# A change to a kernel

A Trainium2 kernel in Tile. Each change is traced through the code before it is run; then its result is given, and at the end why.

## The inputs

From the reference program:

~~~python
D_MODEL = 2048
BATCH = 1
SEQ = 256
DEPTH = 1
SB_HEADS = 8
SB_HEAD_DIM = 128
SB_WIDTH = SB_HEADS * SB_HEAD_DIM
SB_BLOCK = 128
SSD_D_INNER = 2048
SSD_HEAD_DIM = 64
SSD_HEADS = SSD_D_INNER // SSD_HEAD_DIM
SSD_GROUPS = 8
SSD_HEADS_PER_GROUP = SSD_HEADS // SSD_GROUPS
SSD_STATE = 128
SSD_CONV = 4
SSD_CHUNK = 256
SSD_CONV_CH = SSD_D_INNER + 2 * SSD_GROUPS * SSD_STATE
MEM_LEN = 256
MEM_HEADS = 4
MEM_HEAD_DIM = 256
MEM_WIDTH = MEM_HEADS * MEM_HEAD_DIM
N_BRANCHES = 3
NORM_EPS = 1e-6
IN_SPLITS = (SB_WIDTH, SB_WIDTH, SB_WIDTH, SB_WIDTH,
             SSD_D_INNER, SSD_CONV_CH, SSD_HEADS,
             MEM_WIDTH, MEM_WIDTH,
             N_BRANCHES * D_MODEL)
IN_WIDTH = sum(IN_SPLITS)
kernel_name = 'hybrid_stickbreak_ssd_memory_gated'
_drawn_inputs = setup_inputs
def setup_inputs(seed: int = 0) -> dict:
    key = jax.random.key(seed)
    ks = jax.random.split(key, 20)
    def dense(k, fan_in, fan_out):
        return jax.random.normal(k, (DEPTH, fan_in, fan_out), jnp.float32) * fan_in ** -0.5
    def gain(k, dim):
        return 1.0 + 0.02 * jax.random.normal(k, (DEPTH, dim), jnp.float32)
    dt0 = jnp.exp(jax.random.uniform(ks[8], (DEPTH, SSD_HEADS), jnp.float32,
                                     float(np.log(1e-3)), float(np.log(1e-1))))
    dt_bias = dt0 + jnp.log(-jnp.expm1(-dt0))
    a_log = jnp.log(jax.random.uniform(ks[9], (DEPTH, SSD_HEADS), jnp.float32, 1.0, 16.0))
    return {
        'x': jax.random.normal(ks[0], (BATCH, SEQ, D_MODEL), jnp.float32),
        'mem': jax.random.normal(ks[1], (BATCH, MEM_LEN, D_MODEL), jnp.float32),
        'norm_w': gain(ks[2], D_MODEL),
        'mem_norm_w': gain(ks[3], D_MODEL),
        'w_in': dense(ks[4], D_MODEL, IN_WIDTH),
        'b_gate': 0.01 * jax.random.normal(ks[5], (DEPTH, N_BRANCHES * D_MODEL), jnp.float32),
        'conv_w': jax.random.normal(ks[6], (DEPTH, SSD_CONV, SSD_CONV_CH), jnp.float32) * SSD_CONV ** -0.5,
        'conv_b': 0.01 * jax.random.normal(ks[7], (DEPTH, SSD_CONV_CH), jnp.float32),
        'dt_bias': dt_bias,
        'a_log': a_log,
        'd_skip': 1.0 + 0.1 * jax.random.normal(ks[10], (DEPTH, SSD_HEADS), jnp.float32),
        'ssd_norm_w': gain(ks[11], SSD_D_INNER),
        'w_mem_kv': dense(ks[12], D_MODEL, 2 * MEM_WIDTH),
        'w_branch_sb': dense(ks[13], SB_WIDTH, D_MODEL),
        'w_branch_ssd': dense(ks[14], SSD_D_INNER, D_MODEL),
        'w_branch_mem': dense(ks[15], MEM_WIDTH, D_MODEL),
        'w_out': dense(ks[16], D_MODEL, D_MODEL),
        'final_norm_w': 1.0 + 0.02 * jax.random.normal(ks[17], (D_MODEL,), jnp.float32),
    }
def setup_inputs(seed=0):
    import zlib
    import numpy as np
    out = dict(_drawn_inputs(seed))
    spreads = {}
    factors = {'norm_w': 3.555,
     'mem_norm_w': 8.0,
     'b_gate': 26.698,
     'conv_b': 58.076,
     'ssd_norm_w': 48.512,
     'final_norm_w': 8.01,
     'd_skip': 8.0}
    for name, (base, spread) in spreads.items():
        noise = np.random.default_rng([zlib.crc32(name.encode()), seed]).standard_normal(out[name].shape)
        drawn = base * np.exp(spread * noise) if base else spread * noise
        out[name] = __import__('jax').numpy.asarray(drawn.astype(out[name].dtype))
    for name, factor in factors.items():
        out[name] = (out[name] * factor).astype(out[name].dtype)
    return out
~~~

## The kernel

This version passes the check below.

~~~python
import heapq
from collections import deque
from contextlib import ExitStack
import concourse.bass as bass
import concourse.tile as tile
from concourse import mybir
from concourse.masks import make_identity
from concourse._compat import with_exitstack
F32 = mybir.dt.float32
F32R = mybir.dt.float32r
AF = mybir.ActivationFunctionType
ALU = mybir.AluOpType
AX = mybir.AxisListType
P = 128
D = 2048
T = 256
NKT = D // P
GW = 512
KC = 2
KCC = 4
EPS = 1e-6
RAWB = 4
LATE = 3
WARM = 8
LATE_C = 2
NEG = -1.0e30
SB_HEADS = 8
MEM_HEADS = 4
SSD_GROUPS = 8
SSD_HEADS = 32
C_SBQ, C_SBK, C_SBV, C_SBZ = 0, 1024, 2048, 3072
C_SSDZ, C_XBC, C_DT = 4096, 6144, 10240
C_MEMQ, C_MEMZ, C_GATE = 10272, 11296, 12320
@with_exitstack
def trunk_kernel(
    ctx: ExitStack,
    tc: tile.TileContext,
    x, mem, x_cols, mem_cols, w_cols, w_in, b_gate, dt_bias, a_log,
    d_skip, w_mem_kv, w_branch_sb, w_branch_ssd, w_branch_mem,
    w_out, final_norm_w, out,
):
    nc = tc.nc
    const = ctx.enter_context(tc.tile_pool(name="const", bufs=1))
    big = ctx.enter_context(tc.tile_pool(name="big", bufs=16))
    stage = ctx.enter_context(tc.tile_pool(name="stage", bufs=3))
    tmp = ctx.enter_context(tc.tile_pool(name="tmp", bufs=2))
    sm = ctx.enter_context(tc.tile_pool(name="sm", bufs=4))
    dram = ctx.enter_context(tc.tile_pool(name="dram", bufs=1, space=bass.MemoryType.DRAM))
    psA = ctx.enter_context(tc.tile_pool(name="psA", bufs=2, space=bass.MemoryType.PSUM))
    psB = ctx.enter_context(tc.tile_pool(name="psB", bufs=4, space=bass.MemoryType.PSUM))
    cnt = [0]
    def nm(s):
        cnt[0] += 1
        return f"{s}_{cnt[0]}"
    def slot(shape, dt=F32, n="slot"):
        return big.tile(shape, dt, tag="slot", name=nm(n))
    def t4(shape, n="t4"):
        return tmp.tile(shape, F32, tag="t4", name=nm(n), bufs=2)
    def ta(shape, n):
        return tmp.tile(shape, F32, tag="ta", name=nm(n), bufs=4)
    def tb(shape, n, dt=F32):
        return tmp.tile(shape, dt, tag="tb", name=nm(n), bufs=4)
    def tq(shape, n):
        return tmp.tile(shape, F32, tag="tq", name=nm(n), bufs=2)
    def small(shape, n="small"):
        return sm.tile(shape, F32, tag="small", name=nm(n), bufs=12)
    def small2(shape, n):
        return tmp.tile(shape, F32, tag="cu", name=nm(n), bufs=2)
    def bank(shape, n="bank"):
        return psB.tile(shape, F32, tag="bank", name=nm(n))
    ctx.enter_context(tc.manual_schedule())
    wcols = const.tile([P, 192], F32, name="wcols")
    normw, ssdw, convb = wcols[:, 0:16], wcols[:, 16:32], wcols[:, 32:64]
    convw = wcols[:, 64:192].rearrange("p (j i) -> p j i", i=32)
    ones = const.tile([P, P], F32, name="ones")
    nc.gpsimd.memset(ones, 1.0)
    ident = const.tile([P, P], F32, name="ident")
    make_identity(nc, ident)
    mhalf = const.tile([P, 2], F32, name="mhalf")
    nc.gpsimd.memset(mhalf, -0.5)
    warm = bank([P, P], "warm")
    def keep_warm(n):
        for _ in range(n):
            nc.tensor.matmul(warm, ones, ones, start=True, stop=True)
    keep_warm(WARM)
    tri = const.tile([P, P], F32, name="tri")
    nc.gpsimd.affine_select(out=tri, in_=ones, compare_op=ALU.is_ge, fill=0.0,
                            base=0, pattern=[[1, P]], channel_multiplier=-1)
    smask = const.tile([P, P], F32, name="smask")
    past = const.tile([P, P], F32, name="past")
    nc.gpsimd.memset(past, 0.0)
    nc.gpsimd.affine_select(out=smask, in_=past, compare_op=ALU.is_gt, fill=NEG, base=0,
                            pattern=[[1, P]], channel_multiplier=-1)
    nc.gpsimd.affine_select(out=past, in_=ones, compare_op=ALU.is_ge, fill=0.0, base=0,
                            pattern=[[1, P]], channel_multiplier=-1)
    drow = const.tile([P, SSD_HEADS], F32, name="drow")
    rs_mem = const.tile([P, 2], F32, name="rs_mem")
    rs_x = const.tile([P, 2], F32, name="rs_x")
    rbc_m = const.tile([P, T], F32, name="rbc_m")
    rbc_x = const.tile([P, T], F32, name="rbc_x")
    dts = const.tile([P, 2, SSD_HEADS], F32, name="dts")
    nac = const.tile([P, 2, SSD_HEADS], F32, name="nac")
    edge = const.tile([P, 2, SSD_HEADS], F32, name="edge")
    def rsqrt_mean(dst, ss, n, k):
        m = small([P, k], "ms")
        nc.gpsimd.tensor_scalar(m, ss, 1.0 / n, EPS, ALU.mult, ALU.add)
        nc.gpsimd.tensor_tensor(dst, m, mhalf[:, 0:k], ALU.pow)
    def split(*parts):
        for hi, _, src, scale in parts:
            nc.scalar.activation(hi, src, AF.Copy, **({} if scale is None else {"scale": scale}))
        for hi, lo, src, scale in parts:
            h32 = hi.bitcast(F32)
            if scale is None:
                nc.vector.tensor_tensor(lo, src, h32, ALU.subtract)
            else:
                nc.vector.scalar_tensor_tensor(lo, src, scale, h32, ALU.mult, ALU.subtract)
    class Cols:
        def __init__(self, nk, n):
            self.hl = [slot([P, 4, 2, T], F32R, n) for _ in range(nk // 4)]
        def at(self, kt, n=None):
            s = self.hl[kt // 4]
            k = kt % 4 if n is None else slice(kt % 4, kt % 4 + n)
            return s[:, k, 0], s[:, k, 1]
        def both(self, kt):
            return self.hl[kt // 4][:, kt % 4]
    lanes = [deque(), deque()]
    late = []
    now = [0]
    def defer(fn, chunks=LATE):
        cnt[0] += 1
        heapq.heappush(late, (now[0] + chunks, cnt[0], fn))
    def advance(lane):
        while lane:
            try:
                next(lane[0])
                return
            except StopIteration:
                lane.popleft()
    def pump():
        now[0] += 1
        while late and late[0][0] <= now[0]:
            heapq.heappop(late)[2]()
        advance(lanes[now[0] % 2])
    def finish():
        while lanes[0] or lanes[1]:
            for lane in lanes:
                advance(lane)
    def drain():
        while lanes[0] or lanes[1] or late:
            pump()
    def silu(a, chunks=LATE):
        defer(lambda: nc.scalar.activation(a, a, AF.Silu), chunks)
    def load_chunk(w, c0, width, k0, kc):
        raw = stage.tile([P, kc, width], F32, tag="raw", name=nm("raw"), bufs=RAWB)
        nc.sync.dma_start(
            raw, w[k0 * P:(k0 + kc) * P, c0:c0 + width].rearrange("(k p) n -> p k n", p=P))
        return raw
    def gemm_cols(lhs, nk, w, c0, evac):
        acc = psA.tile([P, 2, 2, T], F32, tag="acc", name=nm("acc"), bufs=2)
        for k0 in range(0, nk, KCC):
            raw = load_chunk(w, c0, 2 * P, k0, KCC)
            wh = stage.tile([P, KCC, 2 * P], F32R, tag="wh", name=nm("wh"))
            wl = stage.tile([P, KCC, 2 * P], F32R, tag="wl", name=nm("wl"))
            split((wh, wl, raw, None))
            for kt in range(k0, k0 + KCC):
                first, last = kt == 0, kt == nk - 1
                for b in range(2):
                    nc.tensor.matmul(acc[:, b], wh[:, kt - k0, b * P:(b + 1) * P],
                                     lhs.both(kt), start=first, stop=False,
                                     skip_group_check=True)
                for b in range(2):
                    nc.tensor.matmul(acc[:, b, 1], wl[:, kt - k0, b * P:(b + 1) * P],
                                     lhs.at(kt)[0], start=False, stop=last,
                                     skip_group_check=True)
            pump()
        defer(lambda: evac(acc), LATE_C)
    def fold(dst, acc):
        nc.scalar.activation(dst, acc[:, :, 1], AF.Copy)
        nc.vector.tensor_tensor(dst, acc[:, :, 0], dst, ALU.add)
    def gemm(lhs, nk, w, c0, evac, along=None, sizes=None):
        acc2 = psA.tile([P, 2, GW], F32, tag="acc", name=nm("acc"), bufs=2)
        acc = [acc2[:, 0], acc2[:, 1]]
        k0 = 0
        for kc in sizes or [KC] * (nk // KC):
            raw = load_chunk(w, c0, GW, k0, kc)
            wh = stage.tile([P, kc, GW], F32R, tag="wh", name=nm("wh"))
            wl = stage.tile([P, kc, GW], F32R, tag="wl", name=nm("wl"))
            split((wh, wl, raw, None))
            if along is not None:
                along(k0)
            for j in range(kc):
                kt = k0 + j
                lh, ll = lhs.at(kt)
                first, last = kt == 0, kt == nk - 1
                for t in range(2):
                    a = acc[t]
                    tt = slice(t * P, (t + 1) * P)
                    nc.tensor.matmul(a, lh[:, tt], wh[:, j], start=first, stop=False)
                    nc.tensor.matmul(a, lh[:, tt], wl[:, j], start=False, stop=False)
                    nc.tensor.matmul(a, ll[:, tt], wh[:, j], start=False, stop=last)
            k0 += kc
            pump()
        defer(lambda: evac(acc))
    def to_cols(dst, b0):
        def evac(acc):
            fold(dst[:, b0:b0 + 2], acc)
        return evac
    def to_split_cols(dst, b0, scale=None):
        def evac(acc):
            u = tmp.tile([P, 2, T], F32, tag="cu", name=nm("u"), bufs=2)
            fold(u, acc)
            if scale is not None:
                nc.vector.tensor_tensor(u, u, scale.unsqueeze(1).to_broadcast([P, 2, T]),
                                        ALU.mult)
            defer(lambda: split((*dst.at(b0, 2), u, None)), 1)
        return evac
    def to_split_rows(hi, lo, c0, scales):
        def evac(acc):
            split(*[(hi[:, t, c0:c0 + GW], lo[:, t, c0:c0 + GW], acc[t], scales[:, t:t + 1])
                    for t in range(2)])
        return evac
    def to_rows(dst, c0):
        def evac(acc):
            for t in range(2):
                nc.scalar.activation(dst[:, t, c0:c0 + GW], acc[t], AF.Copy)
        return evac
    def load_cols(src, n):
        raw = [slot([P, 8, T], F32, n) for _ in range(2)]
        def part(k0, k1):
            nc.sync.dma_start(raw[k0 // 8][:, k0 % 8:(k1 - 1) % 8 + 1],
                              src[:, k0 * T:k1 * T].rearrange("p (k t) -> p k t", t=T))
        return raw, part
    def split_cols(raw, dst, w, k0):
        split(*[(*dst.at(k), raw[k // 8][:, k % 8], w[:, k:k + 1]) for k in (k0, k0 + 1)])
    def load_rows(src, q):
        r = t4([P, 2, GW], "rows")
        nc.scalar.dma_start(
            r, src[:, q * GW:(q + 1) * GW].rearrange("(t p) n -> p t n", p=P))
        return r
    def squares(r, ss, q):
        for t in range(2):
            nc.scalar.activation(r[:, t], r[:, t], AF.Square, accum_out=ss[:, t, q:q + 1])
    def scale_steps(rs, rbc, ss):
        ms = small([P, 2], "ms")
        nc.vector.tensor_reduce(ms, ss, AX.X, ALU.add)
        nc.vector.tensor_scalar(ms, ms, 1.0 / D, EPS, ALU.mult, ALU.add)
        nc.gpsimd.tensor_tensor(rs, ms, mhalf, ALU.pow)
        yield
        dg = tq([P, 2, P], "dg")
        for t in range(2):
            nc.vector.tensor_scalar(dg[:, t], ident, rs[:, t:t + 1], None, ALU.mult)
        yield
        pb = bank([P, T], "rbc")
        nc.tensor.matmul(pb, ones, dg.rearrange("p t k -> p (t k)"), start=True, stop=True)
        yield
        nc.vector.tensor_copy(rbc, pb)
        yield
    memT = Cols(NKT, "memT")
    hT = Cols(NKT, "hT")
    mraw, mload = load_cols(mem_cols[:, NKT:], "mraw")
    xraw, xload = load_cols(x_cols, "xraw")
    ss_m = const.tile([P, 2, 4], F32, name="ss_m")
    ss_x = const.tile([P, 2, 4], F32, name="ss_x")
    kT = Cols(8, "kT")
    vh = slot([P, 2, 1024], F32R, "vh")
    vl = slot([P, 2, 1024], F32R, "vl")
    def along0(k0):
        if k0 == 0:
            split((*memT.at(0), mem0, memw[:, 0:1]))
            mload(1, 2)
        elif k0 < 4:
            split((*memT.at(k0), mraw[0][:, k0], memw[:, k0:k0 + 1]))
            mload(k0 + 1, k0 + (3 if k0 == 3 else 2))
        else:
            split_cols(mraw, memT, memw, k0)
            if k0 < 14:
                mload(k0 + 2, k0 + 4)
        if k0 == 6:
            nc.sync.dma_start(wcols, w_cols)
            nc.sync.dma_start(drow, d_skip.partition_broadcast(P))
        if k0 >= 8:
            q = k0 // 2 - 4
            r = load_rows(mem, q)
            defer(lambda: squares(r, ss_m, q), 2)
    def along1(k0):
        if k0 < 8:
            q = k0 // 2
            r = load_rows(x, q)
            defer(lambda: squares(r, ss_x, q), 2)
            if q == 3:
                defer(lambda: scale_x(scale_steps(rs_x, rbc_x, ss_x)), 3)
        xload(k0, k0 + 2)
    x_ready = []
    def scale_x(steps):
        for _ in steps:
            defer(lambda: scale_x(steps), 1)
            return
        for k in range(0, NKT, 2):
            defer(lambda k=k: scale_pair(k), 3 * k // 4)
    def scale_pair(k):
        part = xraw[k // 8][:, k % 8:k % 8 + 2]
        nc.vector.tensor_tensor(part, part, rbc_x.unsqueeze(1).to_broadcast([P, 2, T]),
                                ALU.mult)
        split_cols(xraw, hT, normw, k)
        x_ready.append(k)
    head = tb([P, NKT + T], "head")
    memw, mem0 = head[:, 0:NKT], head[:, NKT:]
    nc.scalar.dma_start(head, mem_cols[:, 0:NKT + T])
    nc.scalar.preload_act_table_set("silu_and_others")
    def later(acc):
        lanes[0].append(scale_steps(rs_mem, rbc_m, ss_m))
        defer(lambda: to_split_rows(vh, vl, 0, rs_mem)(acc), 4)
    gemm(memT, NKT, w_mem_kv, 1024, later, along=along0,
         sizes=[1] * 4 + [2] * 6)
    gemm(memT, NKT, w_mem_kv, 1024 + GW, to_split_rows(vh, vl, GW, rs_mem), along=along1)
    for g in range(4):
        gemm_cols(memT, NKT, w_mem_kv, 2 * g * P, to_split_cols(kT, 2 * g, rbc_m))
    finish()
    assert len(x_ready) == NKT // 2
    acT = dram.tile([SSD_HEADS, T], F32, name="acT")
    def dt_steps():
        w = t4([P, 10, 2, SSD_HEADS], "dtw")
        xv, ab, den, r, z, po, adt = (w[:, i] for i in range(7))
        av, dtb, arow, fold = w[:, 7, 0], w[:, 8, 0], w[:, 8, 1], w[0:64, 9, 0]
        nc.scalar.dma_start(dtb, dt_bias.partition_broadcast(P))
        nc.scalar.dma_start(arow, a_log.partition_broadcast(P))
        nc.gpsimd.tensor_tensor(fold, ident[0:64, 0:32], ident[0:64, 32:64], ALU.add)
        acc = bank([64, T], "dtp")
        for kt in range(NKT):
            for i, part in enumerate(hT.at(kt)):
                nc.tensor.matmul(acc, wd2[:, kt].rearrange("p a b -> p (a b)"), part,
                                 start=(kt + i == 0), stop=(kt == NKT - 1 and i == 1))
            if kt % 4 == 3:
                yield
        dT = tq([64, T], "dT")
        nc.vector.tensor_copy(dT, acc)
        yield
        acc = bank([P, 2, SSD_HEADS], "dtr")
        for t in range(2):
            nc.tensor.matmul(acc[:, t], dT[:, t * P:(t + 1) * P], fold, start=True, stop=True)
        yield
        nc.vector.tensor_tensor(xv, acc, dtb.unsqueeze(1).to_broadcast([P, 2, SSD_HEADS]),
                                ALU.add)
        nc.scalar.activation(ab, xv, AF.Abs)
        nc.scalar.activation(ab, ab, AF.Exp, scale=-1.0)
        nc.scalar.activation(av, arow, AF.Exp)
        yield
        nc.vector.tensor_scalar(den, ab, 2.0, None, ALU.add)
        nc.vector.reciprocal(r, den)
        nc.vector.tensor_tensor(r, r, ab, ALU.mult)
        nc.vector.tensor_tensor(z, r, r, ALU.mult)
        nc.vector.tensor_scalar(po, z, 2.0 / 19.0, 2.0 / 17.0, ALU.mult, ALU.add)
        for k in range(15, 0, -2):
            nc.vector.tensor_tensor(po, po, z, ALU.mult)
            nc.vector.tensor_scalar(po, po, 2.0 / k, None, ALU.add)
            if k % 4 == 3:
                yield
        nc.vector.tensor_tensor(po, po, r, ALU.mult)
        nc.vector.scalar_tensor_tensor(dts.rearrange("p a b -> p (a b)"),
                                       xv.rearrange("p a b -> p (a b)"), 0.0,
                                       po.rearrange("p a b -> p (a b)"), ALU.max, ALU.add)
        nc.vector.tensor_tensor(adt, dts, av.unsqueeze(1).to_broadcast([P, 2, SSD_HEADS]),
                                ALU.mult)
        yield
        ps = bank([P, 3, SSD_HEADS], "acps")
        nc.tensor.matmul(ps[:, 0], tri, adt[:, 0], start=True, stop=True)
        nc.tensor.matmul(ps[:, 1], tri, adt[:, 1], start=True, stop=True)
        nc.tensor.matmul(ps[:, 2], ones, adt[:, 0], start=True, stop=True)
        yield
        nc.vector.tensor_copy(nac, ps[:, 0:2])
        nc.vector.tensor_tensor(edge[:, 0], nac[:, 0], ps[:, 2], ALU.subtract)
        nc.vector.tensor_scalar(edge[:, 1], nac[:, 1], -1.0, None, ALU.mult)
        nc.scalar.activation(edge, edge, AF.Exp)
        yield
        pt = bank([SSD_HEADS, T], "act")
        for t in range(2):
            nc.tensor.transpose(pt[:, t * P:(t + 1) * P], nac[:, t], ident)
        yield
        at = tq([SSD_HEADS, T], "at")
        nc.vector.tensor_scalar(at, pt, -1.0, None, ALU.mult)
        nc.scalar.dma_start(acT, at)
        yield
    wdt = tb([P, NKT, SSD_HEADS], "wdt")
    nc.sync.dma_start(wdt, w_in[:, C_DT:C_DT + SSD_HEADS].rearrange("(k p) n -> p k n", p=P))
    wd2 = tmp.tile([P, NKT, 2, SSD_HEADS], F32R, tag="t4", name=nm("wd2"), bufs=2)
    def start_dt():
        split((wd2[:, :, 0], wd2[:, :, 1], wdt, None))
        lanes[0].append(dt_steps())
    defer(start_dt, 4)
    qM = Cols(8, "qM")
    zM = slot([P, 8, T], F32, "zM")
    zS = slot([P, 8, T], F32, "zS")
    for g in range(4):
        gemm_cols(hT, NKT, w_in, C_MEMQ + 2 * g * P, to_split_cols(qM, 2 * g))
    for dst, c0 in ((zM, C_MEMZ), (zS, C_SBZ)):
        for g in range(4):
            gemm_cols(hT, NKT, w_in, c0 + 2 * g * P, to_cols(dst, 2 * g))
    oM = Cols(8, "oM")
    def mem_head(h):
        lg = bank([P, 2, T], "mlg")
        for t in range(2):
            for d in range(2):
                qh, ql = (a[:, t * P:(t + 1) * P] for a in qM.at(2 * h + d))
                kh, kl = kT.at(2 * h + d)
                nc.tensor.matmul(lg[:, t], qh, kh, start=(d == 0), stop=False)
                nc.tensor.matmul(lg[:, t], qh, kl, start=False, stop=False)
                nc.tensor.matmul(lg[:, t], ql, kh, start=False, stop=(d == 1))
        yield
        mx = small([P, 2], "mx")
        nc.vector.tensor_reduce(mx, lg, AX.X, ALU.max)
        nmx = small([P, 2], "nmx")
        nc.vector.tensor_scalar(nmx, mx, -1.0 / 16.0, None, ALU.mult)
        pr = ta([P, 2, T], "mpr")
        sums = small([P, 2], "sums")
        for t in range(2):
            nc.scalar.activation(pr[:, t], lg[:, t], AF.Exp, bias=nmx[:, t:t + 1],
                                 scale=1.0 / 16.0, accum_out=sums[:, t:t + 1])
        rec = small([P, 2], "rec")
        nc.vector.reciprocal(rec, sums)
        for t in range(2):
            nc.vector.tensor_scalar(pr[:, t], pr[:, t], rec[:, t:t + 1], None, ALU.mult)
        yield
        pp = bank([P, 2, T], "mpp")
        for m in range(2):
            for t in range(2):
                nc.tensor.transpose(pp[:, m, t * P:(t + 1) * P], pr[:, t, m * P:(m + 1) * P],
                                    ident)
        yield
        ph = tb([P, 2, T], "mph", F32R)
        pl = tb([P, 2, T], "mpl", F32R)
        split((ph, pl, pp, None))
        yield
        po = bank([P, 2, T], "mpo")
        for d in range(2):
            for m in range(2):
                cs = slice(h * T + d * P, h * T + (d + 1) * P)
                nc.tensor.matmul(po[:, d], vh[:, m, cs], ph[:, m], start=(m == 0), stop=False)
                nc.tensor.matmul(po[:, d], vh[:, m, cs], pl[:, m], start=False, stop=False)
                nc.tensor.matmul(po[:, d], vl[:, m, cs], ph[:, m], start=False, stop=(m == 1))
        yield
        o = tq([P, 2, T], "mo")
        nc.vector.tensor_tensor(o, po, zM[:, 2 * h:2 * h + 2], ALU.mult)
        split((*oM.at(2 * h, 2), o, None))
        yield
    def start_mem():
        nc.scalar.preload_act_table_set("natural_log_exp_and_others")
        for h in range(MEM_HEADS):
            lanes[1 - h % 2].append(mem_head(h))
    for i, z in enumerate((zM, zS)):
        for q in range(2):
            silu(z[:, 4 * q:4 * q + 4], LATE + 2 * i + q)
    defer(start_mem, LATE + 4)
    qS = slot([P, 8, T], F32, "qS")
    kS = slot([P, 8, T], F32, "kS")
    vS = slot([P, 2, 1024], F32, "vS")
    for dst, c0 in ((qS, C_SBQ), (kS, C_SBK)):
        for g in range(4):
            gemm_cols(hT, NKT, w_in, c0 + 2 * g * P, to_cols(dst, 2 * g))
    for g in range(2):
        gemm(hT, NKT, w_in, C_SBV + g * GW, to_rows(vS, g * GW))
    oS = Cols(8, "oS")
    ra = const.tile([P, P], F32R, name="ra")
    rb = const.tile([P, P], F32R, name="rb")
    def sb_head(h):
        hs = slice(h * P, (h + 1) * P)
        lg = bank([P, 3, P], "slg")
        nc.tensor.matmul(lg[:, 0:3:2], kS[:, h, 0:P], qS[:, h], start=True, stop=True)
        nc.tensor.matmul(lg[:, 1], kS[:, h, P:T], qS[:, h, P:T], start=True, stop=True)
        yield
        lm = ta([P, 3, P], "lm")
        nc.vector.scalar_tensor_tensor(lm[:, 0:2], lg[:, 0:2], 128.0 ** -0.5,
                                       smask.unsqueeze(1).to_broadcast([P, 2, P]),
                                       ALU.mult, ALU.add)
        nc.vector.tensor_scalar(lm[:, 2], lg[:, 2], 128.0 ** -0.5, None, ALU.mult)
        yield
        sp = t4([P, 3, P], "sp")
        nc.scalar.activation(sp, lm, AF.Abs)
        nc.scalar.activation(sp, sp, AF.Exp, scale=-1.0)
        nc.scalar.activation(sp, sp, AF.Ln, bias=ones[:, 0:1])
        yield
        nc.vector.scalar_tensor_tensor(sp, lm, 0.0, sp, ALU.max, ALU.add)
        nc.gpsimd.tensor_tensor(lm, lm, sp, ALU.subtract)
        yield
        sph = tb([P, 3, P], "sph", F32R)
        spl = tb([P, 3, P], "spl", F32R)
        split((sph, spl, sp, None))
        yield
        cu = bank([P, 4, P], "scu")
        for i, a in enumerate((sph, spl)):
            nc.tensor.matmul(cu[:, 0:3], ra, a, start=(i == 0), stop=False,
                             skip_group_check=True)
            nc.tensor.matmul(cu[:, 2:4], rb, a[:, 1:3], start=False, stop=(i == 1),
                             skip_group_check=True)
        yield
        nc.vector.tensor_tensor(lm, lm, cu[:, 0:3], ALU.subtract)
        yield
        nc.scalar.activation(lm, lm, AF.Exp)
        yield
        po = bank([P, T], "spo")
        nc.tensor.matmul(po, vS[:, 0, hs], lm[:, 0:3:2], start=True, stop=False,
                         skip_group_check=True)
        nc.tensor.matmul(po[:, P:T], vS[:, 1, hs], lm[:, 1], start=False, stop=True,
                         skip_group_check=True)
        yield
        o = tq([P, T], "so")
        nc.vector.tensor_tensor(o, po, zS[:, h], ALU.mult)
        split((*oS.at(h), o, None))
        yield
    def start_sb():
        nc.gpsimd.tensor_tensor(tri, ones, tri, ALU.subtract)
        nc.scalar.activation(ra, tri, AF.Copy)
        nc.scalar.activation(rb, ones, AF.Copy)
        for h in range(SB_HEADS):
            lanes[h % 2].append(sb_head(h))
    defer(start_sb)
    zD = [slot([P, D], F32, "zD") for _ in range(2)]
    def z_evac(c0):
        def evac(acc):
            for t in range(2):
                nc.scalar.activation(zD[t][:, c0:c0 + GW], acc[t], AF.Copy)
        return evac
    for g in range(4):
        gemm(hT, NKT, w_in, C_SSDZ + g * GW, z_evac(g * GW))
    cT = [slot([P, 8, T], F32, "cT") for _ in range(4)]
    def conv_evac(i0):
        def evac(acc):
            u = tmp.tile([P, 2, T], F32, tag="cu", name=nm("cu"), bufs=2)
            fold(u, acc)
            for b in range(2):
                defer(lambda b=b: taps(u[:, b], i0 + b), 1 + 2 * b)
        def taps(u, i):
            a = cT[i // 8][:, i % 8]
            nc.vector.tensor_scalar(a, u, convw[:, 3, i:i + 1], convb[:, i:i + 1], ALU.mult,
                                    ALU.add)
            for s in range(1, 4):
                nc.vector.scalar_tensor_tensor(a[:, s:T], u[:, 0:T - s],
                                               convw[:, 3 - s, i:i + 1], a[:, s:T],
                                               ALU.mult, ALU.add)
        return evac
    waiting = [zD[i // 2][:, (i % 2) * 1024:(i % 2 + 1) * 1024] for i in range(4)]
    for i, g in enumerate((4, 5, 6, 7, 0, 1, 2, 3)):
        for j in range(2):
            gemm_cols(hT, NKT, w_in, C_XBC + g * GW + 2 * j * P, conv_evac(4 * g + 2 * j))
        waiting.append(cT[g // 2][:, 4 * (g % 2):4 * (g % 2) + 4])
        if i >= 4:
            for j in range(3):
                silu(waiting.pop(0), 10 if not waiting else 1 + j)
    oD = []
    ssd_done = []
    def ssd_group(g):
        heads = slice(4 * g, 4 * g + 4)
        cs = slice(g * T, (g + 1) * T)
        xp = bank([P, 2, T], "xp")
        for b in range(2):
            i = 2 * g + b
            for t in range(2):
                nc.tensor.transpose(xp[:, t, b * P:(b + 1) * P],
                                    cT[i // 8][:, i % 8, t * P:(t + 1) * P], ident)
        dec = []
        for h0 in (4 * g, 4 * g + 2):
            d = ta([P, 2, 2, P], "dec")
            nc.scalar.dma_start(d.rearrange("p h q t -> p h (q t)"),
                                acT[h0:h0 + 2].partition_broadcast(P))
            dec.append(d)
        yield
        xn = tb([P, 2, T], "xn")
        nc.scalar.activation(xn, xp, AF.Copy)
        xs = tb([P, 2, T], "xs")
        xe = tq([P, 3, P], "xe")
        by_head = lambda a: a.rearrange("p (h c) -> p h c", c=64)
        wide = lambda a: a[:, heads].unsqueeze(2).to_broadcast([P, 4, 64])
        xoff = xe[:, 0:2].rearrange("p a b -> p (a b)")
        for t in range(2):
            nc.gpsimd.tensor_tensor(by_head(xs[:, t]), by_head(xn[:, t]), wide(dts[:, t]),
                                    ALU.mult)
            nc.gpsimd.tensor_tensor(by_head(xn[:, t]), by_head(xn[:, t]), wide(drow), ALU.mult)
        nc.gpsimd.tensor_tensor(by_head(xoff), by_head(xs[:, 0]), wide(edge[:, 0]), ALU.mult)
        cb = bank([P, 4, P], "cb")
        bT, cTT = cT[2], cT[3]
        nc.tensor.matmul(cb[:, 0:2], bT[:, g, 0:P], cTT[:, g], start=True, stop=True)
        nc.tensor.matmul(cb[:, 2], bT[:, g, P:T], cTT[:, g, P:T], start=True, stop=True)
        yield
        for i, d in enumerate(dec):
            for e in range(2):
                for q in range(2):
                    h = 4 * g + 2 * i + e
                    nc.vector.tensor_scalar(d[:, e, q], d[:, e, q], nac[:, q, h:h + 1], 0.0,
                                            ALU.add, ALU.min)
        yield
        for d in dec:
            nc.scalar.activation(d, d, AF.Exp)
        yield
        nc.scalar.activation(xe[:, 2], cb[:, 1], AF.Copy)
        cbm = small2([P, 2, P], "cbm")
        nc.vector.tensor_tensor(cbm, cb[:, 0:3:2], past.unsqueeze(1).to_broadcast([P, 2, P]),
                                ALU.mult)
        for d in dec:
            nc.vector.tensor_tensor(d, d, cbm.unsqueeze(1).to_broadcast([P, 2, 2, P]),
                                    ALU.mult)
        yield
        y = bank([P, 2, T], "y")
        for e in range(4):
            xc = slice(e * 64, (e + 1) * 64)
            for q in range(2):
                nc.tensor.matmul(y[:, q, xc], dec[e // 2][:, e % 2, q], xs[:, q, xc], start=True, stop=True)
        off = bank([P, T], "off")
        nc.tensor.matmul(off, xe[:, 2], xoff, start=True, stop=True)
        yield
        nc.vector.tensor_tensor(by_head(xoff), by_head(off), wide(edge[:, 1]), ALU.mult)
        nc.vector.tensor_tensor(xn[:, 1], xn[:, 1], xoff, ALU.add)
        nc.vector.tensor_tensor(xn, y, xn, ALU.add)
        ss = small([P, 2], "gss")
        for t in range(2):
            nc.vector.tensor_tensor(xn[:, t], xn[:, t], zD[t][:, cs], ALU.mult)
        yield
        for t in range(2):
            nc.scalar.activation(xs[:, t], xn[:, t], AF.Square, accum_out=ss[:, t:t + 1])
        rs = small([P, 2], "grs")
        rsqrt_mean(rs, ss, T, 2)
        yield
        for t in range(2):
            nc.scalar.activation(zD[t][:, cs], xn[:, t], AF.Copy, scale=rs[:, t:t + 1])
        ssd_done.append(g)
        yield
    def ssd_cols(g):
        while len(ssd_done) < SSD_GROUPS:
            yield
        if not oD:
            oD.append(Cols(NKT, "oD"))
        ot = bank([P, 2, T], "dot")
        for b in range(2):
            c = (2 * g + b) * P
            for t in range(2):
                nc.tensor.transpose(ot[:, b, t * P:(t + 1) * P], zD[t][:, c:c + P], ident)
        yield
        split(*[(*oD[0].at(2 * g + b), ot[:, b], ssdw[:, 2 * g + b:2 * g + b + 1])
                for b in range(2)])
        yield
    def start_ssd():
        for i in range(SSD_GROUPS):
            lanes[i % 2].append(ssd_group(i))
        for i in range(SSD_GROUPS):
            lanes[i % 2].append(ssd_cols(i))
    defer(start_ssd, 8)
    merged = [slot([P, D], F32, "merged") for _ in range(2)]
    mT = []
    def merged_cols(k0):
        ps = bank([P, 2, T], "mt")
        for j in range(2):
            for t in range(2):
                nc.tensor.transpose(ps[:, j, t * P:(t + 1) * P],
                                    merged[t][:, (k0 + j) * P:(k0 + j + 1) * P], ident)
        defer(lambda: split((*mT[0].at(k0, 2), ps, None)), 2)
    def gate_evac(c0, sig):
        nc.scalar.dma_start(sig[:, 0], b_gate[c0:c0 + GW].partition_broadcast(P))
        def evac(acc):
            for t in (1, 0):
                nc.vector.tensor_tensor(sig[:, t], acc[t], sig[:, 0], ALU.add)
            defer(lambda: nc.scalar.activation(sig, sig, AF.Sigmoid), 1)
        return evac
    def branch_evac(br, g, sig):
        cs = slice(g * GW, (g + 1) * GW)
        def evac(acc):
            for t in range(2):
                if br == 0:
                    nc.vector.tensor_tensor(merged[t][:, cs], acc[t], sig[:, t], ALU.mult)
                else:
                    nc.vector.tensor_tensor(sig[:, t], acc[t], sig[:, t], ALU.mult)
                    nc.gpsimd.tensor_tensor(merged[t][:, cs], merged[t][:, cs], sig[:, t],
                                            ALU.add)
            if br == 2:
                for pr in range(2):
                    defer(lambda pr=pr: merged_cols(4 * g + 2 * pr), 1)
        return evac
    branches = ((4096, oM, 8, w_branch_mem), (0, oS, 8, w_branch_sb), (2048, None, 16, w_branch_ssd))
    for br, (g0, src, nk, wb) in enumerate(branches):
        if br == 2:
            finish()
            mT.append(Cols(NKT, "mT"))
            src = oD[0]
        for g in range(4):
            sig = t4([P, 2, GW], "sig")
            gemm(hT, NKT, w_in, C_GATE + g0 + g * GW, gate_evac(g0 + g * GW, sig))
            gemm(src, nk, wb, g * GW, branch_evac(br, g, sig))
    yo = [slot([P, D], F32, "yo") for _ in range(2)]
    fw = slot([P, D], F32, "fw")
    nc.scalar.dma_start(fw, final_norm_w.partition_broadcast(P))
    ssy = const.tile([P, 2, 5], F32, name="ssy")
    msy = const.tile([P, 2], F32, name="msy")
    def out_half(t, g, acc, xr):
        cs = slice(g * GW, (g + 1) * GW)
        nc.vector.tensor_tensor(yo[t][:, cs], acc, xr, ALU.add)
        junk = tq([P, GW], "junk")
        nc.scalar.activation(junk, yo[t][:, cs], AF.Square, accum_out=ssy[:, t, g:g + 1])
        nc.gpsimd.tensor_tensor(yo[t][:, cs], yo[t][:, cs], fw[:, cs], ALU.mult)
        if g == 2:
            s1 = small([P, 1], "fs")
            nc.vector.tensor_reduce(s1, ssy[:, t, 0:3], AX.X, ALU.add)
            nc.vector.tensor_scalar(msy[:, t:t + 1], s1, 1.0 / D, EPS, ALU.mult, ALU.add)
    def last_cols(t, cs, acc, xr):
        for c in range(cs.start, cs.stop, T):
            yc = yo[t][:, 3 * GW + c:3 * GW + c + T]
            nc.vector.tensor_tensor(yc, acc[:, c - cs.start:c - cs.start + T], xr[:, c:c + T],
                                    ALU.add)
            junk = tq([P, T], "junk")
            q = ssy[:, t, 3 + c // T:4 + c // T]
            nc.scalar.activation(junk, yc, AF.Square, accum_out=q)
            nc.gpsimd.tensor_scalar(msy[:, t:t + 1], q, 1.0 / D, msy[:, t:t + 1], ALU.mult,
                                    ALU.add)
            nc.vector.tensor_tensor(yc, yc, fw[:, 3 * GW + c:3 * GW + c + T], ALU.mult)
    def write_out(t):
        rs = small([P, 1], "frs")
        nc.gpsimd.tensor_tensor(rs, msy[:, t:t + 1], mhalf[:, 0:1], ALU.pow)
        for c0, c1, eng, dma in ((0, 512, nc.vector, nc.sync), (512, 896, nc.scalar, nc.scalar),
                                 (896, 1408, nc.vector, nc.sync),
                                 (1408, 1664, nc.scalar, nc.scalar),
                                 (1664, 2048, nc.vector, nc.sync)):
            o = yo[t][:, c0:c1]
            if eng is nc.vector:
                eng.tensor_scalar(o, o, rs, None, ALU.mult)
            else:
                eng.activation(o, o, AF.Copy, scale=rs)
            dma.dma_start(out[t * P:(t + 1) * P, c0:c1], o)
    def x_chunk(g):
        xr = t4([P, 2, GW], "xr")
        nc.scalar.dma_start(
            xr, x[:, g * GW:(g + 1) * GW].rearrange("(t p) n -> p t n", p=P))
        return xr
    def out_evac(g):
        xr = x_chunk(g)
        def evac(acc):
            for t in range(2):
                out_half(t, g, acc[t], xr[:, t])
        return evac
    for g in range(3):
        gemm(mT[0], NKT, w_out, g * GW, out_evac(g))
    g = 3
    xr = x_chunk(g)
    his, los = [], []
    for k0 in range(0, NKT, KC):
        if k0 % 4 == 0:
            his.append(slot([P, 4, GW], F32R, "wlh"))
            los.append(slot([P, 4, GW], F32R, "wll"))
        raw = load_chunk(w_out, g * GW, GW, k0, KC)
        split((his[-1][:, k0 % 4:k0 % 4 + KC], los[-1][:, k0 % 4:k0 % 4 + KC], raw, None))
    drain()
    for t in range(2):
        tt = slice(t * P, (t + 1) * P)
        for cs in (slice(0, GW),) if t == 0 else (slice(0, T), slice(T, GW)):
            acc = psA.tile([P, 2, GW], F32, tag="acc", name=nm("acc"),
                           bufs=2)[:, 0, 0:cs.stop - cs.start]
            for kt in range(NKT):
                lh, ll = mT[0].at(kt)
                wh, wl = his[kt // 4][:, kt % 4, cs], los[kt // 4][:, kt % 4, cs]
                nc.tensor.matmul(acc, lh[:, tt], wh, start=(kt == 0), stop=False)
                nc.tensor.matmul(acc, lh[:, tt], wl, start=False, stop=False)
                nc.tensor.matmul(acc, ll[:, tt], wh, start=False, stop=(kt == NKT - 1))
            last_cols(t, cs, acc, xr[:, t])
        write_out(t)
_INS = ['x', 'mem', 'x_cols', 'mem_cols', 'w_cols', 'w_in', 'b_gate', 'dt_bias', 'a_log', 'd_skip',
        'w_mem_kv', 'w_branch_sb', 'w_branch_ssd', 'w_branch_mem', 'w_out',
        'final_norm_w']
_OUT = ((T, D), 'float32')
def lay_out(inputs):
    import numpy as _np
    a = {}
    for name, v in inputs.items():
        v = _np.ascontiguousarray(v)
        a[name] = v if name == 'final_norm_w' else v.reshape(v.shape[1:])
    for name in ('x', 'mem'):
        a[name + '_cols'] = a[name].T.reshape(NKT, P, T).transpose(1, 0, 2).reshape(P, -1)
    a['mem_cols'] = _np.concatenate([a['mem_norm_w'].reshape(-1, P).T, a['mem_cols']], axis=1)
    a['w_cols'] = _np.concatenate([a[n].reshape(-1, P).T for n in
                                   ('norm_w', 'ssd_norm_w', 'conv_b', 'conv_w')], axis=1)
    return {n: _np.ascontiguousarray(a[n]) for n in _INS}
def kernel(**inputs):
    import concourse.bacc as _bacc
    from concourse.bass_utils import run_bass_kernel_spmd as _run
    nc = _bacc.Bacc("TRN2", target_bir_lowering=False, num_devices=1)
    arrays, args = {}, []
    for name, a in lay_out(inputs).items():
        arrays[f"in_{name}_dram"] = a
        args.append(nc.dram_tensor(f"in_{name}_dram", a.shape, mybir.dt.from_np(a.dtype),
                                   kind="ExternalInput").ap())
    o = nc.dram_tensor("out_0_dram", _OUT[0], F32, kind="ExternalOutput").ap()
    with tile.TileContext(nc) as tc:
        trunk_kernel(tc, *args, o)
    r = _run(nc, [arrays], core_ids=[0])
    return r.results[0]["out_0_dram"].reshape(1, T, D)
~~~

## The check

Each version is built for the chip and then run in the instruction-level simulator with its race detector on. The run must end, and the outputs must be finite and agree with the reference within bounds. A version can fail by a data race, a semaphore race, a deadlock, NaN or inf, wrong values, a read of memory that it has not written, or a refusal by the build. The simulator fills memory that was never written with NaN and refuses most reads of bytes that still belong to an earlier tile. Tile gives a tile its slot at its first write; tiles of one tag take their slots in the order in which the code first writes them, while other ready work may be reordered; a deadlock over slots is found when the kernel is built.

## Change 1, to the kernel above

~~~diff
--- before.py
+++ after.py
@@ -155,9 +155,11 @@
         nc.sync.dma_start(
             raw, w[k0 * P:(k0 + kc) * P, c0:c0 + width].rearrange("(k p) n -> p k n", p=P))
         return raw
-    def gemm_cols(lhs, nk, w, c0, evac):
+    def gemm_cols(lhs, nk, w, c0, evac, ready=None):
         acc = psA.tile([P, 2, 2, T], F32, tag="acc", name=nm("acc"), bufs=2)
         for k0 in range(0, nk, KCC):
+            if ready is not None:
+                ready(k0)
             raw = load_chunk(w, c0, 2 * P, k0, KCC)
             wh = stage.tile([P, KCC, 2 * P], F32R, tag="wh", name=nm("wh"))
             wl = stage.tile([P, KCC, 2 * P], F32R, tag="wl", name=nm("wl"))
@@ -278,37 +280,41 @@
         if k0 == 6:
             nc.sync.dma_start(wcols, w_cols)
             nc.sync.dma_start(drow, d_skip.partition_broadcast(P))
-        if k0 >= 8:
-            q = k0 // 2 - 4
-            r = load_rows(mem, q)
-            defer(lambda: squares(r, ss_m, q), 2)
+        if k0 >= 10:
+            row_squares(mem, ss_m, k0 // 2 - 5)
+    def row_squares(src, ss, q):
+        r = load_rows(src, q)
+        defer(lambda: squares(r, ss, q), 3)
     def along1(k0):
-        if k0 < 8:
-            q = k0 // 2
-            r = load_rows(x, q)
-            defer(lambda: squares(r, ss_x, q), 2)
-            if q == 3:
-                defer(lambda: scale_x(scale_steps(rs_x, rbc_x, ss_x)), 3)
-        xload(k0, k0 + 2)
+        if k0 == 0:
+            row_squares(mem, ss_m, 3)
+        elif k0 < 10:
+            row_squares(x, ss_x, k0 // 2 - 1)
+        elif k0 == 10:
+            defer(lambda: scale_x(scale_steps(rs_x, rbc_x, ss_x)), 3)
+            for k in range(0, NKT, 4):
+                defer(lambda k=k: xload(k, k + 4), 1 + k // 2)
     x_ready = []
     def scale_x(steps):
         for _ in steps:
             defer(lambda: scale_x(steps), 1)
             return
         for k in range(0, NKT, 2):
-            defer(lambda k=k: scale_pair(k), 3 * k // 4)
+            defer(lambda k=k: scale_pair(k), 1 + 7 * k // 8)
     def scale_pair(k):
         part = xraw[k // 8][:, k % 8:k % 8 + 2]
         nc.vector.tensor_tensor(part, part, rbc_x.unsqueeze(1).to_broadcast([P, 2, T]),
                                 ALU.mult)
         split_cols(xraw, hT, normw, k)
         x_ready.append(k)
+    def wait_x(k0):
+        assert len(x_ready) >= k0 // 2 + 2, (k0, x_ready)
     head = tb([P, NKT + T], "head")
     memw, mem0 = head[:, 0:NKT], head[:, NKT:]
     nc.scalar.dma_start(head, mem_cols[:, 0:NKT + T])
     nc.scalar.preload_act_table_set("silu_and_others")
     def later(acc):
-        lanes[0].append(scale_steps(rs_mem, rbc_m, ss_m))
+        defer(lambda: lanes[0].append(scale_steps(rs_mem, rbc_m, ss_m)), 1)
         defer(lambda: to_split_rows(vh, vl, 0, rs_mem)(acc), 4)
     gemm(memT, NKT, w_mem_kv, 1024, later, along=along0,
          sizes=[1] * 4 + [2] * 6)
@@ -316,7 +322,6 @@
     for g in range(4):
         gemm_cols(memT, NKT, w_mem_kv, 2 * g * P, to_split_cols(kT, 2 * g, rbc_m))
     finish()
-    assert len(x_ready) == NKT // 2
     acT = dram.tile([SSD_HEADS, T], F32, name="acT")
     def dt_steps():
         w = t4([P, 10, 2, SSD_HEADS], "dtw")
@@ -391,7 +396,8 @@
     zM = slot([P, 8, T], F32, "zM")
     zS = slot([P, 8, T], F32, "zS")
     for g in range(4):
-        gemm_cols(hT, NKT, w_in, C_MEMQ + 2 * g * P, to_split_cols(qM, 2 * g))
+        gemm_cols(hT, NKT, w_in, C_MEMQ + 2 * g * P, to_split_cols(qM, 2 * g),
+                  ready=None if g else wait_x)
     for dst, c0 in ((zM, C_MEMZ), (zS, C_SBZ)):
         for g in range(4):
             gemm_cols(hT, NKT, w_in, c0 + 2 * g * P, to_cols(dst, 2 * g))
~~~

### Trace

**Step 1. The diff, hunk by hunk.**
- `gemm_cols` gains `ready=None`, called with k0 before each chunk's load. It touches no buffer.
- `along0`: mem rows are loaded for `k0 >= 10` (q = 0, 1, 2) instead of `k0 >= 8` (q = 0..3).
- `row_squares`: `load_rows` (tag "t4"), then `squares` deferred by 3 instead of 2.
- `along1`: k0=0 loads mem q=3, and k0=2..8 load x q=0..3. At k0=10, `scale_x` and four `xload` calls of four k-tiles each are deferred.
- `scale_x`: the pair delays become `1 + 7 * k // 8`. `wait_x` is a Python assert.
- `later`: appending the mem `scale_steps` is deferred by 1.
- The assert after `finish()` goes, and the first C_MEMQ `gemm_cols` takes `ready=wait_x`.

**Step 2. The pump clock.** `pump` raises `now[0]` and then runs everything due. The first gemm has ten chunks, with k0 = 0,1,2,3,4,6,8,10,12,14 at now = 0..9. The second gemm's eight chunks start at now = 10..17. The four memT `gemm_cols` calls run from now = 18 to 34.

**Step 3. Are all mem squares written before their sum?** Mem q=0,1,2 load at now 7,8,9, so their squares come at 10,11,12. Mem q=3 loads at now 10, so its squares come at 13. `later` is also due at 13 with a lower count, so it runs before those squares. It only defers the append, which lands at 14, and `ss_m` is full by then. Lane 0 advances on even counts: `rs_mem` at 14, `dg` at 16, matmul at 18, `rbc_m` at 20. `to_split_rows(... rs_mem)` runs at 17, and the first `rbc_m` reader at 22 + 2 = 24. That closes this one.

**Step 4. The x statistics.** x q=0..3 load at now 11..14, with squares at 14..17. `scale_x` is deferred at now 15 by 3, so it starts at 18, after the last squares. Its steps fall at 18 (`rs_x`), 19 (`dg`), 20 (matmul) and 21 (`rbc_x`). The generator ends at 22 and queues the pairs.

**Step 5. xload against scale_pair.** `1 + k // 2` gives 1, 3, 5, 7, so the loads fall at 16, 18, 20 and 22. Slices: (0,4) gives 0:4, (4,8) gives 4:8, (8,12) gives tile 1 0:4, and (12,16) gives 4:8. All 16 k-tiles are written. The pairs for k = 0,2,...,14 have delays 1,2,4,6,8,9,11,13 and run at 23,24,26,28,30,31,33,35. Each follows its load. `lambda k=k` binds k, and `row_squares` has its own locals for r, ss and q.

**Step 6. Can wait_x fire?** At now 34 seven pairs are ready and two are needed. At 35 all eight are ready and four are needed. At 36 and 37, six and eight are needed. `hT.at(14)` is written at 35 and first read in chunk k0=12 at 37. The assert holds. `start_dt` comes at 38, so `dt_steps` also reads a full hT.

**Step 7. The "slot" tag.** memT 4, hT 4, mraw 2, xraw 2, kT 2, vh and vl make 16, the pool's `bufs=16`. qM is first written at its split, at pump 41. mraw, memT and xraw have had their last accesses emitted by 35. Moving xraw's first write later raises no demand.

**Step 8. The "t4" tag.** `t4` has `bufs=2`, unchanged. How many rows tiles are live in code order? The sequence is:
- now 7: `nc.scalar.dma_start` writes mem q0; pump 8 runs no squares.
- now 8: the DMA writes mem q1; pump 9 runs no squares.
- now 9: the DMA writes mem q2; only then does pump 10 emit squares of q0.

The third first-write therefore stands before the only release of the first tile. With the old delay of 2, a tile loaded at n was squared in pump n+2, before the load at n+2, so exactly two were live. The new delay makes three.

**Step 9. Who waits for whom?** The q2 DMA is issued by ScalarE's queue and needs q0's slot. That slot is released after `nc.scalar.activation(r[:, t], ..., AF.Square, ...)` on q0, which also sits on ScalarE, later in code. The Trainium skill's PSUM page calls ScalarE's queue strict FIFO, and its DMA page says semaphore waits happen on the issuing sequencer before dispatch. If code order is kept, the DMA's wait blocks the squares that would end it. The same pattern returns at now 10 for q3 against q1, and on through x q3.

**Step 10. Can reordering open the cycle?** Squares of q0 depend only on q0's DMA, so a scheduler free to move ready work could place them ahead of the q2 DMA. The kernel enters `tc.manual_schedule()`, and its `defer`, `pump` and lanes exist to fix the order by hand. Whether ready work still moves in that mode is not in the printed lines. Other tags were counted for comparison. Two `sig` tiles overlap at most; `dec` uses 2 per lane, four in all; `y` and `off` use 2 per lane, four banks; `wd2` with `dtw` makes two. None of these exceeds its count in code order.

**Step 11. Other pools.** "tq": mem `dg` spans 16–18 and x `dg` 19–20, within two slots. "bank": `warm` ends early, and the two `rbc` banks span 18–20 and 20–21, within four. "acc": the first gemm's accumulator is evacuated at 17, before the third accumulator's first write at now 18. No new instruction has a new operand form, so engine legality is unchanged.

**Step 12. Weighing.** Values, bindings, load order and the assert all trace clean. The one weak place is the third live rows tile on a two-slot tag, with the waiting DMA and the releasing activation on one in-order queue. A manually ordered schedule would make that a slot deadlock, found at build. The remaining doubt is whether the builder moves the squares forward. The forecast is a deadlock.

Verdict before the run: it deadlocks (chance of passing: 36 in 100).

### Result

The version deadlocked.

~~~text
DeadlockException: Deadlock detected!
Tile rows_54_329 (needed by I-330, InstDMACopy from kernel.py::239) is waiting for a slot of tag 't4' of pool 'tmp' (bufs=2); all of that tag's slots are held by rows_44_280, rows_49_305.
Tile raw_81_438 (needed by I-439, InstDMACopy from kernel.py::155) is waiting for a slot of tag 'raw' of pool 'stage' (bufs=4); all of that tag's slots are held by raw_58_346, raw_63_368, raw_68_390, raw_75_412.
If the tiles on a line above must be live at the same time, raise bufs= for their tag or give some of them another tag.
  line 792, in kernel: with tile.TileContext(nc) as tc:
~~~

## Trying a fix

Steps 8 and 9 found it: `rows_44` and `rows_49` are mem q0 and q1, holding both t4 slots; `rows_54`, q2, stands before q0's squares. The second line follows: `raw_58` to `raw_75` await splits behind that DMA. Delay 2 supplies the release first for every row tile.

~~~diff
--- before.py
+++ after.py
@@ -285,5 +285,5 @@
     def row_squares(src, ss, q):
         r = load_rows(src, q)
-        defer(lambda: squares(r, ss, q), 3)
+        defer(lambda: squares(r, ss, q), 2)
     def along1(k0):
         if k0 == 0:
~~~

Row loads run at now 7 to 14 without a gap, and each tile's squares now fall in pump n+2, before the load at n+2, so two tiles are live at most. The last mem squares come at 12 and the last x squares at 16, ahead of their sums at 14 and 18. No space is added, and later xload and scale_pair times stay put. A hidden fault elsewhere in the change is the remaining risk, and it looks small. Chance of passing: 93 in 100.

The patched version passed the check.

The run confirms that delay 2 clears the deadlock, and the patched version, not run on a chip, passes the whole check. The patch cures the fault and adds no order beyond what two slots need. It gives up the longer wait before the squares; the moved loads, `xload` and `wait_x` stay. Another place to mend is `bufs` of `t4`, at 4 KiB more per partition, untested for space.

## Why change 1 failed

A tag with `bufs=2` admits a third first write only after the last use of one of the two tiles that hold its slots, so at least one such use must not stand behind the write, either on the same in-order queue or through a chain of other waits. Here the rule comes from Tile's slots and from the code order that this build kept on ScalarE's in-order queue. Before the change, the delay of 2 put each release in pump n+2, ahead of that chunk's load.

On a chip. The build stops while the instructions are being ordered, so no program exists and nothing reaches a chip.

On a chip. The build stops while the instructions are being ordered, so no program exists and nothing reaches a chip.

The trace in hindsight. Steps 8 and 9 decided it, and both hold on a recount. Step 10 left open whether the squares could be moved ahead of the load under `tc.manual_schedule()`. The deadlock settles that they were not in this build; that doubt rested on builder behaviour outside the printed lines. The trace named no second fault, and the patched version showed none in the check.

To carry over. When a change lengthens the delay between a tile's load and its last reader in a hand-ordered schedule, count the tiles of that tag first written before an earlier one's releasing instruction is emitted, and compare the count with `bufs`. If the count is larger, check whether the releases stand behind the waiting write, either on the same in-order queue or through a chain of other waits.
